# Pre-norm rework: token scaling moved ahead of the transposes that build the h tiles, in the conv mixer, FFN and GLA layers

A Trainium2 kernel in Tile, reviewed for correctness before it was run.

## The reference

~~~python
import jax, jax.numpy as jnp
from jax import lax
import numpy as np
D_MODEL = 2048
BATCH = 1
SEQ = 256
DEPTH = 2
CHUNK = 64
N_MIXERS = 4
EPS = 1e-6
N_MOD = 6
CONV_WIDTH = 31
GLA_HEADS = 4
GLA_DK = D_MODEL // (2 * GLA_HEADS)
GLA_DV = D_MODEL // GLA_HEADS
GLA_GATE_RANK = 16
GLA_GATE_TEMP = 16.0
RET_HEADS = 8
RET_DK = D_MODEL // RET_HEADS
RET_DV = 2 * RET_DK
ROPE_BASE = 10000.0
SGU_CHUNK = 128
SGU_HEADS = 8
SGU_WIDTH = 2 * D_MODEL
SGU_HEAD_DIM = SGU_WIDTH // SGU_HEADS
FFN_HIDDEN = 5632
FFN_CONV_WIDTH = 3
GLA_IN = 2 * GLA_HEADS * GLA_DK + 2 * GLA_HEADS * GLA_DV + GLA_GATE_RANK
RET_IN = 2 * RET_HEADS * RET_DK + 2 * RET_HEADS * RET_DV
kernel_name = 'hybrid_streaming_encoder_interleaved'
def _n_uses(m):
    return (DEPTH - m + N_MIXERS - 1) // N_MIXERS
def _rms(x):
    x32 = x.astype(jnp.float32)
    return x32 * lax.rsqrt(jnp.mean(jnp.square(x32), axis=-1, keepdims=True) + EPS)
def _rms_norm(x, g):
    return (_rms(x) * g.astype(jnp.float32)).astype(x.dtype)
def _layer_norm(x, g, b):
    x32 = x.astype(jnp.float32)
    mu = jnp.mean(x32, axis=-1, keepdims=True)
    var = jnp.mean(jnp.square(x32 - mu), axis=-1, keepdims=True)
    y = (x32 - mu) * lax.rsqrt(var + EPS) * g.astype(jnp.float32) + b.astype(jnp.float32)
    return y.astype(x.dtype)
def _causal_dwconv(x, w, b):
    k = w.shape[0]
    xp = jnp.pad(x, ((0, 0), (k - 1, 0), (0, 0)))
    y = lax.conv_general_dilated(xp, w[:, None, :].astype(x.dtype), (1,), 'VALID',
                                 dimension_numbers=('NWC', 'WIO', 'NWC'),
                                 feature_group_count=x.shape[-1])
    return y + b
def _to_chunks(t):
    B, L, H, d = t.shape
    return t.reshape(B, L // CHUNK, CHUNK, H, d).transpose(1, 0, 3, 2, 4)
def _from_chunks(t):
    nC, B, H, C, d = t.shape
    return t.transpose(1, 0, 3, 2, 4).reshape(B, nC * C, H, d)
def _rotary(t, pos):
    half = t.shape[-1] // 2
    inv_freq = ROPE_BASE ** (-jnp.arange(half, dtype=jnp.float32) / half)
    ang = pos.astype(jnp.float32)[:, None] * inv_freq
    cos = jnp.cos(ang)[None, :, None, :]
    sin = jnp.sin(ang)[None, :, None, :]
    t1, t2 = t[..., :half], t[..., half:]
    return jnp.concatenate([t1 * cos - t2 * sin, t1 * sin + t2 * cos], axis=-1)
def _conv_module(h, w_in, dw_w, dw_b, ln_g, ln_b, w_out):
    a, gate = jnp.split(h @ w_in, 2, axis=-1)
    z = _causal_dwconv(a * jax.nn.sigmoid(gate), dw_w, dw_b)
    z = jax.nn.silu(_layer_norm(z, ln_g, ln_b))
    return z @ w_out
def _gla_mixer(h, w_in, w_gate, b_gate, norm_g, w_out):
    B, L, _ = h.shape
    f32 = jnp.float32
    hk, hv = GLA_HEADS * GLA_DK, GLA_HEADS * GLA_DV
    q, k, v, r, g_low = jnp.split(h @ w_in, [hk, 2 * hk, 2 * hk + hv, 2 * hk + 2 * hv], axis=-1)
    log_a = jax.nn.log_sigmoid((g_low @ w_gate + b_gate).astype(f32)) / GLA_GATE_TEMP
    q = _to_chunks(q.astype(f32).reshape(B, L, GLA_HEADS, GLA_DK)) * GLA_DK ** -0.5
    k = _to_chunks(k.astype(f32).reshape(B, L, GLA_HEADS, GLA_DK))
    v = _to_chunks(v.astype(f32).reshape(B, L, GLA_HEADS, GLA_DV))
    b = jnp.cumsum(_to_chunks(log_a.reshape(B, L, GLA_HEADS, GLA_DK)), axis=3)
    b_last = b[..., -1:, :]
    e_pos, e_neg = jnp.exp(b), jnp.exp(-b)
    q_fwd, k_fwd = q * e_pos, k * e_neg
    q_bwd, k_bwd = q * e_neg, k * e_pos
    s_fwd = jnp.einsum('nbhtd,nbhsd->nbhts', q_fwd, k_fwd)
    s_bwd = jnp.einsum('nbhtd,nbhsd->nbhts', q_bwd, k_bwd)
    causal = jnp.tril(jnp.ones((CHUNK, CHUNK), dtype=bool))
    scores = jnp.where(causal, s_fwd, s_bwd)
    o_intra = jnp.einsum('nbhts,nbhsv->nbhtv', scores, v)
    k_state = k * jnp.exp(b_last - b)
    decay = jnp.exp(b_last[..., 0, :])
    def step(state, xs):
        q_c, k_c, v_c, d_c = xs
        o = jnp.einsum('bhtd,bhdv->bhtv', q_c, state)
        state = state * d_c[..., None] + jnp.einsum('bhsd,bhsv->bhdv', k_c, v_c)
        return state, o
    state0 = jnp.zeros((B, GLA_HEADS, GLA_DK, GLA_DV), f32)
    _, o_inter = lax.scan(step, state0, (q_fwd, k_state, v, decay))
    o = _rms(_from_chunks(o_intra + o_inter)) * norm_g.astype(f32)
    o = o.reshape(B, L, hv).astype(h.dtype) * jax.nn.silu(r)
    return o @ w_out
def _retention_mixer(h, w_in, w_out):
    B, L, _ = h.shape
    f32 = jnp.float32
    hk, hv = RET_HEADS * RET_DK, RET_HEADS * RET_DV
    q, k, v, g = jnp.split(h @ w_in, [hk, 2 * hk, 2 * hk + hv], axis=-1)
    pos = jnp.arange(L)
    q = _rotary(q.astype(f32).reshape(B, L, RET_HEADS, RET_DK), pos)
    k = _rotary(k.astype(f32).reshape(B, L, RET_HEADS, RET_DK), pos) * RET_DK ** -0.5
    v = v.astype(f32).reshape(B, L, RET_HEADS, RET_DV)
    q, k, v = _to_chunks(q), _to_chunks(k), _to_chunks(v)
    log_g = jnp.log1p(-jnp.exp2(-5.0 - jnp.arange(RET_HEADS, dtype=f32)))
    idx = jnp.arange(CHUNK, dtype=f32)
    d_intra = jnp.exp(log_g[:, None, None] * jnp.abs(idx[:, None] - idx[None, :]))
    q_in = q * jnp.exp(log_g[:, None] * (idx + 1.0))[:, :, None]
    k_in = k * jnp.exp(log_g[:, None] * (CHUNK - 1.0 - idx))[:, :, None]
    chunk_decay = jnp.exp(log_g * CHUNK)[None, :, None, None]
    scores = jnp.einsum('nbhtd,nbhsd->nbhts', q, k) * d_intra
    o_intra = jnp.einsum('nbhts,nbhsv->nbhtv', scores, v)
    def step(state, xs):
        q_c, k_c, v_c = xs
        o = jnp.einsum('bhtd,bhdv->bhtv', q_c, state)
        state = state * chunk_decay + jnp.einsum('bhsd,bhsv->bhdv', k_c, v_c)
        return state, o
    state0 = jnp.zeros((B, RET_HEADS, RET_DK, RET_DV), f32)
    _, o_inter = lax.scan(step, state0, (q_in, k_in, v))
    o = _rms(_from_chunks(o_intra + o_inter))
    o = o.reshape(B, L, hv).astype(h.dtype) * jax.nn.silu(g)
    return o @ w_out
def _sgu_mixer(h, w_in, ln_g, ln_b, w_s, b_s, w_out):
    B, L, _ = h.shape
    u, v = jnp.split(jax.nn.gelu(h @ w_in, approximate=False), 2, axis=-1)
    v = _layer_norm(v, ln_g, ln_b).reshape(B, L // SGU_CHUNK, SGU_CHUNK, SGU_HEADS, SGU_HEAD_DIM)
    p = jnp.arange(SGU_CHUNK)
    mask = (p[None, :] // CHUNK) <= (p[:, None] // CHUNK)
    w = jnp.where(mask[None], w_s, 0)
    sv = jnp.einsum('hij,bnjhd->bnihd', w, v) + b_s.T[None, None, :, :, None]
    return (u * sv.reshape(B, L, SGU_WIDTH)) @ w_out
def _conv_ffn(h, w_in, conv_w, conv_b, w_out):
    a, b = jnp.split(h @ w_in, 2, axis=-1)
    a = _causal_dwconv(a, conv_w, conv_b)
    return (jax.nn.silu(a) * b) @ w_out
def setup_inputs(seed: int = 0) -> dict:
    key = jax.random.key(seed)
    ks = iter(jax.random.split(key, 32))
    f32 = jnp.float32
    def nrm(shape, scale):
        return jax.random.normal(next(ks), shape, f32) * scale
    D, F = D_MODEL, FFN_HIDDEN
    nA, nB, nC, nD = (_n_uses(m) for m in range(N_MIXERS))
    return {
        'x': nrm((BATCH, SEQ, D), 1.0),
        'c': nrm((BATCH, D), 1.0),
        'ada_w': nrm((DEPTH, D, N_MOD * D), 0.5 * D ** -0.5),
        'ada_b': nrm((DEPTH, N_MOD * D), 0.02),
        'norm_g': 1.0 + nrm((DEPTH, 4, D), 0.05),
        'ffn_w_in': nrm((DEPTH, D, 2 * F), D ** -0.5),
        'ffn_conv_w': nrm((DEPTH, FFN_CONV_WIDTH, F), FFN_CONV_WIDTH ** -0.5),
        'ffn_conv_b': nrm((DEPTH, F), 0.02),
        'ffn_w_out': nrm((DEPTH, F, D), F ** -0.5),
        'cm_w_in': nrm((nA, D, 2 * D), D ** -0.5),
        'cm_dw_w': nrm((nA, CONV_WIDTH, D), CONV_WIDTH ** -0.5),
        'cm_dw_b': nrm((nA, D), 0.02),
        'cm_ln_g': 1.0 + nrm((nA, D), 0.05),
        'cm_ln_b': nrm((nA, D), 0.05),
        'cm_w_out': nrm((nA, D, D), D ** -0.5),
        'gla_w_in': nrm((nB, D, GLA_IN), D ** -0.5),
        'gla_w_gate': nrm((nB, GLA_GATE_RANK, GLA_HEADS * GLA_DK), GLA_GATE_RANK ** -0.5),
        'gla_b_gate': nrm((nB, GLA_HEADS * GLA_DK), 0.1),
        'gla_norm_g': 1.0 + nrm((nB, GLA_DV), 0.05),
        'gla_w_out': nrm((nB, GLA_HEADS * GLA_DV, D), (GLA_HEADS * GLA_DV) ** -0.5),
        'ret_w_in': nrm((nC, D, RET_IN), D ** -0.5),
        'ret_w_out': nrm((nC, RET_HEADS * RET_DV, D), (RET_HEADS * RET_DV) ** -0.5),
        'sgu_w_in': nrm((nD, D, 2 * SGU_WIDTH), D ** -0.5),
        'sgu_ln_g': 1.0 + nrm((nD, SGU_WIDTH), 0.05),
        'sgu_ln_b': nrm((nD, SGU_WIDTH), 0.05),
        'sgu_w_s': nrm((nD, SGU_HEADS, SGU_CHUNK, SGU_CHUNK), SGU_CHUNK ** -0.5),
        'sgu_b_s': 1.0 + nrm((nD, SGU_HEADS, SGU_CHUNK), 0.1),
        'sgu_w_out': nrm((nD, SGU_WIDTH, D), SGU_WIDTH ** -0.5),
    }
def reference(x, c, ada_w, ada_b, norm_g, ffn_w_in, ffn_conv_w, ffn_conv_b, ffn_w_out,
              cm_w_in, cm_dw_w, cm_dw_b, cm_ln_g, cm_ln_b, cm_w_out,
              gla_w_in, gla_w_gate, gla_b_gate, gla_norm_g, gla_w_out,
              ret_w_in, ret_w_out,
              sgu_w_in, sgu_ln_g, sgu_ln_b, sgu_w_s, sgu_b_s, sgu_w_out):
    B, L, D = x.shape
    c_act = jax.nn.silu(c)
    for i in range(DEPTH):
        m, j = i % N_MIXERS, i // N_MIXERS
        mod = (c_act @ ada_w[i] + ada_b[i]).reshape(B, N_MOD, 1, D)
        shift_m, scale_m, gate_m = mod[:, 0], mod[:, 1], mod[:, 2]
        shift_f, scale_f, gate_f = mod[:, 3], mod[:, 4], mod[:, 5]
        h = _rms_norm(x, norm_g[i, 0]) * (1.0 + scale_m) + shift_m
        if m == 0:
            y = _conv_module(h, cm_w_in[j], cm_dw_w[j], cm_dw_b[j], cm_ln_g[j], cm_ln_b[j], cm_w_out[j])
        elif m == 1:
            y = _gla_mixer(h, gla_w_in[j], gla_w_gate[j], gla_b_gate[j], gla_norm_g[j], gla_w_out[j])
        elif m == 2:
            y = _retention_mixer(h, ret_w_in[j], ret_w_out[j])
        else:
            y = _sgu_mixer(h, sgu_w_in[j], sgu_ln_g[j], sgu_ln_b[j], sgu_w_s[j], sgu_b_s[j], sgu_w_out[j])
        x = x + gate_m * _rms_norm(y, norm_g[i, 1])
        h = _rms_norm(x, norm_g[i, 2]) * (1.0 + scale_f) + shift_f
        y = _conv_ffn(h, ffn_w_in[i], ffn_conv_w[i], ffn_conv_b[i], ffn_w_out[i])
        x = x + gate_f * _rms_norm(y, norm_g[i, 3])
    return x
_drawn_inputs = setup_inputs
def setup_inputs(seed=0):
    import zlib
    import numpy as np
    out = dict(_drawn_inputs(seed))
    spreads = {}
    factors = {'ffn_conv_b': 7.492,
     'cm_dw_b': 3.849,
     'cm_ln_g': 2.767,
     'cm_ln_b': 2.882,
     'gla_b_gate': 4.272,
     'gla_norm_g': 4.15}
    for name, (base, spread) in spreads.items():
        noise = np.random.default_rng([zlib.crc32(name.encode()), seed]).standard_normal(out[name].shape)
        drawn = base * np.exp(spread * noise) if base else spread * noise
        out[name] = __import__('jax').numpy.asarray(drawn.astype(out[name].dtype))
    for name, factor in factors.items():
        out[name] = (out[name] * factor).astype(out[name].dtype)
    return out
~~~

## The kernel before

This version passed the check below.

Parts that the change does not touch are left out, as marked.

~~~python
from contextlib import ExitStack
import concourse.bass as bass
import concourse.tile as tile
from concourse import mybir
from concourse._compat import with_exitstack
F32 = mybir.dt.float32
F32R = mybir.dt.float32r
BF16 = mybir.dt.bfloat16
AF = mybir.ActivationFunctionType
ALU = mybir.AluOpType
P = 128
D = 2048
KT = D // P
T = 256
FH = 5632
NF = FH // P
CW = 31
FW = 3
CH = 64
EPS = 1e-6
SPLIT_FIRST = 200
PE_BLOCKS = (5, 7, 9, 11, 12, 13, 14, 15)
NA = 12
STEPS = ((0, 2, 0, 16), (2, 2, 0, 16), (4, 4, 0, 16), (8, 4, 0, 8), (12, 4, 0, 8), (8, 8, 8, 16))
ADA = ((2, 1, 1, 0), (3, 3, 2, 0), (1, 1, 1, 1, 1, 1, 1, 1), (3, 3, 2, 0), (1,) * 4, (1,) * 8)
COLS_CONV = 16
GLA_ORDER = [
# ... lines 28 to 36 left out
COLS_COUT = (0, 0, 0, 1), (1, 1, 1, 1), (1, 1, 0, 0), (0, 0, 0, 0)
ROWS_COUT = (0, 0, 0, 4), (2, 1, 2, 1), (2, 1, 2, 1), (0, 0, 0, 0)
GROUPS = ((0, 16), (16, 16), (32, 12))
C_NG = 0
C_AB = C_NG + 2 * 4 * KT
C_TAP = C_AB + 2 * 6 * KT
C_DWB = C_TAP
C_LNG = C_DWB + KT
C_LNB = C_LNG + KT
C_FW = C_LNB + KT
C_FB = C_FW + 2 * FW * NF
C_BG = C_FB + 2 * NF
C_GN = C_BG + 8
NPAR = C_GN + 4
class Stream:
    def __init__(self, tc, ctx, items, ada_row, ada_col, raw_bufs=4, split_bufs=4):
# ... lines 53 to 57 left out
        self.raw = ctx.enter_context(tc.tile_pool(name="raw", bufs=raw_bufs))
        self.parts = ctx.enter_context(tc.tile_pool(name="parts", bufs=split_bufs))
        self.cols = None
        self.ahead = raw_bufs
        self.loaded = 0
# ... lines 63 to 68 left out
        self.sums = []
        self.hold = None
        self.first = SPLIT_FIRST
        self.index = {it["key"]: i for i, it in enumerate(items)}
    def load(self, upto):
        while self.loaded < min(upto, len(self.items)):
            it = self.items[self.loaded]
            pool = self.cols if it["early"] else self.raw
            r = pool.tile([P, 2048], F32, tag="raw", name=f"raw{self.loaded}")
# ... lines 78 to 80 left out
    def _process(self, i):
# ... lines 82 to 90 left out
        for s in range(0, it["n"], w):
            if it["key"] in self.spare:
                pool, tag = self.spare[it["key"]][:2]
                hi, lo = (pool.tile([P, w], F32R, tag=tag, name=f"{a}{i}_{s}") for a in ("hi", "lo"))
            else:
                hi = self.parts.tile([P, w], F32R, tag="hi", name=f"hi{i}_{s}")
                lo = self.parts.tile([P, w], F32R, tag="lo", name=f"lo{i}_{s}")
            with self.tc.high_priority(self.first):
                a, v = self.hold[0 if s == 0 else 1] if self.hold else (None, None)
                with self.tc.issue_after(a.ins) if a else ExitStack():
                    nc.scalar.copy(hi[:, :w], r[:, s : s + w])
# ... lines 102 to 115 left out
    def run_to(self, n):
        while self.done < min(n, len(self.items)):
            self._process(self.done)
            self.done += 1
    def upto(self, key, finish=True):
        self.run_to(self.index[key] + 1)
        self.flush()
# ... lines 123 to 151 left out
def trunk_kernel(ctx: ExitStack, tc: tile.TileContext, x, cvec, ccol, adar, adac, adah, par, taps, wgate,
                 cin, cout, gin, gv, gout, fin, fout, out):
    nc = tc.nc
    V, A, G = nc.vector, nc.scalar, nc.gpsimd
    PS = bass.MemoryType.PSUM
    const = ctx.enter_context(tc.tile_pool(name="const", bufs=1))
    hpool = ctx.enter_context(tc.tile_pool(name="hpool", bufs=16))
    ypool = ctx.enter_context(tc.tile_pool(name="ypool", bufs=8))
    dram = ctx.enter_context(tc.tile_pool(name="dram", bufs=2, space=bass.MemoryType.DRAM))
    small = ctx.enter_context(tc.tile_pool(name="small", bufs=2))
    psum1 = ctx.enter_context(tc.tile_pool(name="psum1", bufs=1, space=PS))
    cc = const.tile([P, KT], F32, tag="cc", name="cc")
    nc.sync.dma_start(out=cc, in_=ccol)
    ones = const.tile([P, P], F32, tag="ones", name="ones")
    G.memset(ones, 1.0)
    epsb = const.tile([P, 1], F32, tag="epsb", name="epsb")
    G.memset(epsb, EPS)
    onec = const.tile([P, 1], F32, tag="onec", name="onec")
    G.memset(onec, 1.0)
    cz = const.tile([P, KT, 32], F32, tag="cz", name="cz")
    G.memset(cz, 0.0)
    A.activation(cz[:, :, 0], cc, AF.Silu)
    cb = const.tile([P, D], F32, tag="cb", name="cb")
    pr = const.tile([P, NPAR], F32, tag="pr", name="pr")
    ident = const.tile([P, P], F32, tag="ident", name="ident")
    G.memset(ident, 1.0)
    G.affine_select(out=ident, in_=ident, pattern=[[-1, P]], compare_op=ALU.is_equal, fill=0.0, base=0, channel_multiplier=1)
    mask32 = const.tile([P, 32], F32, tag="mask32", name="mask32")
    V.tensor_add(mask32, ident[:, :32], ident[:, 32:64])
    V.tensor_add(mask32, mask32, ident[:, 64:96])
    V.tensor_add(mask32, mask32, ident[:, 96:])
    X = [[const.tile([P, 512], F32, tag=f"x{t}{c}", name=f"x{t}{c}") for c in range(4)] for t in range(2)]
    mod = {(l, m): const.tile([P, KT], F32, tag=f"m{l}{m}", name=f"m{l}{m}") for l in range(2) for m in range(6)}
# ... lines 185 to 206 left out
    def put(e):
        s, kind, m, i = e
        k0, nk = STEPS[s][:2]
        if kind == "col":
            cols.insert(0, (0, m, k0, nk, i))
            fillc(1)
        else:
            rows.insert(0, (0, m, k0 + i))
            fill(1)
    cols += [(0, m, k, 4, i) for m in (2, 4) for k in range(0, KT, 4) for i in range(4)]
# ... lines 217 to 220 left out
    n = 0
    for s, (k0, nk, j0, j1) in enumerate(STEPS):
        for i in range((j1 - j0) * nk // 8):
            wblk(("cin", s, i), cin[n])
# ... lines 225 to 267 left out
    wblk(("g",), gin[32])
    gla_qkv(0)
    gla_qkv(1)
    gla_qkv(2)
    gla_r(0)
    gla_qkv(3)
    gla_r(1)
    gla_r(2)
    gla_r(3)
    for c in range(4):
        for i in range(4):
            wblk(("gout", c, i), gout[i, c])
    assert not rows
    rows += [(1, 5, k) for k in range(KT)]
    ffn_items(1)
    assert not rows
    def ada_row(key, r):
        _, l, m, k = key
        V.tensor_tensor_reduce(out=r, in0=r, in1=cb, scale=1.0, scalar=0.0, op0=ALU.mult, op1=ALU.add,
                               accum_out=mod[l, m][:, k : k + 1])
    def ada_col(key, r):
        _, l, m, k0, nk, i = key
        n = nk * P
        if i == 0:
            apool["t"] = psum1.tile([P, 512], F32, tag="ada", name=f"ada{l}{m}{k0}")[:, :n]
        ps = apool["t"]
        per = D // n
        for j in range(per):
            kt = per * i + j
            nc.tensor.matmul(ps[32 * (j % 4) : 32 * (j % 4) + 32], cz[:, kt], r[:, j * n : (j + 1) * n],
                             start=kt < 4, stop=kt >= KT - 4, tile_position=(0, 32 * (j % 4)))
        if i == KT // per - 1:
            trs = []
            for h in range(0, n, T):
                tr = small.tile([P, T], F32, tag="sq", name=f"adat{l}{m}{k0}{h}", bufs=3)
                V.transpose(out=tr, in_=ps[:, h : h + T])
                trs.append(tr.rearrange("p (c a i) -> p c a i", a=4, i=32))
            def sums():
                pt = apool["sums"](f"adas{l}{m}{k0}")
                for c, tr in enumerate(trs):
                    for a in range(4):
                        nc.tensor.matmul(pt[32 * a : 32 * a + 32, 2 * c : 2 * c + 2], mask32, tr[:, :, a, 0],
                                         start=True, stop=True, tile_position=(0, 32 * a))
                with tc.high_priority(SPLIT_FIRST):
                    V.tensor_add(mod[l, m][:, k0 : k0 + nk], pt[:, :nk], pc(C_AB + l * 96 + m * KT + k0, nk))
            st.sums.append(sums)
    apool = {}
    st = Stream(tc, ctx, items, ada_row, ada_col)
    early = ExitStack()
    st.cols = early.enter_context(tc.tile_pool(name="cols", bufs=4))
    st.load(1)
    for t in range(2):
        for c in range(4):
            nc.sync.dma_start(out=X[t][c], in_=x[t, :, c * 512 : (c + 1) * 512])
    nc.sync.dma_start(out=pr, in_=par)
    st.load(4)
    pp = {"ps": ctx.enter_context(tc.tile_pool(name="psum", bufs=6, space=PS))}
    def mm_blocks(keys, act, nk=KT):
        parts = [st.get(key, 1 if key is keys[-1] else 0) for key in keys]
        pss = [pp["ps"].tile([P, 2 * T], F32, tag="ps", name="ps_" + "_".join(map(str, key))) for key in keys]
        for k in range(nk):
            if isinstance(act, Later):
                act.need(k + 4)
            for ps, (hi, lo) in zip(pss, parts):
                nc.tensor.matmul(ps, hi(k * P), act[k], start=k == 0, stop=False)
                nc.tensor.matmul(ps[:, :T], lo(k * P), act[k][:, :T], start=False, stop=k == nk - 1)
        return pss
    def mm_block(key, act, nk=KT):
        return mm_blocks([key], act, nk)[0]
    def evac(ps, dst):
        t = small.tile([P, T], F32, tag="t", name="t", bufs=3)[: ps.shape[0]]
        A.copy(t, ps[:, T:])
        V.tensor_add(dst, ps[:, :T], t)
    def split(src, dst):
        A.copy(dst[:, :T], src)
        V.tensor_sub(dst[:, T:], src, dst[:, :T].bitcast(F32))
    def token_squares(src, ss, t, c):
        junk = small.tile([P, 512], BF16, tag="sq", name="junk", bufs=3)
        return A.activation(junk, src, AF.Square, accum_out=ss[t][:, c : c + 1])
    def new_sums(name):
        return [small.tile([P, 4], F32, tag=f"ss{t}", name=f"ss{name}{t}") for t in range(2)]
    def token_rstd(ss, name):
        r = small.tile([P, 1], F32, tag="tr", name="tr" + name)
        V.tensor_reduce(r, ss, mybir.AxisListType.X, ALU.add)
        A.activation(r, r, AF.Sqrt, bias=epsb, scale=1.0 / D)
        V.reciprocal(r, r)
        return r
    def warm(func, src):
        d = small.tile([P, 1], F32, tag="warm", name="warm")
        A.activation(d, src[:, :1], func, scale=0.0, bias=onec)
    def rstd_of(acc, n, name):
        r = small.tile([P, T], F32, tag="rstd", name=name, bufs=1)
        A.activation(r, acc, AF.Sqrt, bias=epsb, scale=1.0 / n)
        V.reciprocal(r, r)
        return r
    def add_bias(l, m):
        if ("row", l, m, 0) in st.index:
            st.upto(("row", l, m, KT - 1))
            V.tensor_add(mod[l, m], mod[l, m], pc(C_AB + l * 96 + m * KT, KT))
        else:
            st.upto(("col", l, m, KT - 4, 4, 3))
    def scale_gain(l, which, sc, a=0, n=KT):
        g = pc(C_NG + l * 64 + which * KT + a, n)
        V.scalar_tensor_tensor(mod[l, sc][:, a : a + n], mod[l, sc][:, a : a + n], 1.0, g, ALU.add, ALU.mult)
    def token_diag(ss, name):
        r = token_rstd(ss, name)
        dg = small.tile([P, P], F32, tag="dgx", name="dgx" + name, bufs=2)
        apool["dg"] = V.tensor_scalar_mul(dg, ident, r)
        return dg
    def h_tiles(l, which, sh, sc, dg, ks):
        hs = []
        for k0 in ks[::2]:
            ps = pp["ps"].tile([P, 2, T], F32, tag="ps", name=f"ps_h{l}{which}_{k0}")
            for k in (k0, k0 + 1):
                for t in range(2):
                    nc.tensor.matmul(ps[:, k - k0, t * P : (t + 1) * P], X[t][k // 4][:, (k % 4) * P : (k % 4 + 1) * P],
                                     dg[t], start=True, stop=True)
            for k in (k0, k0 + 1):
                n = ps[:, k - k0]
                h = hpool.tile([P, 2 * T], F32R, tag="h", name=f"h{l}{which}_{k}")
                f = small.tile([P, T], F32, tag="t", name="hn", bufs=3)
                a1, s1 = mod[l, sc][:, k : k + 1], mod[l, sh][:, k : k + 1]
                A.activation(h[:, :T], n, AF.Identity, bias=s1, scale=a1)
                if k % 2:
                    A.activation(f, n, AF.Identity, bias=s1, scale=a1)
                else:
                    V.tensor_scalar(f, n, a1, s1, ALU.mult, ALU.add)
                V.tensor_sub(h[:, T:], f, h[:, :T].bitcast(F32))
                hs.append(h)
        return hs
    def pre_norm(l, which, sh, sc, dg):
        add_bias(l, sh)
        add_bias(l, sc)
        scale_gain(l, which, sc)
        st.prepare(1, 0)
        st.hold = (None, apool["x"]), (apool["sq"], apool["dg"])
        st.prepare(2, 0)
        st.hold = None
        return Later(lambda k: h_tiles(l, which, sh, sc, dg, range(k, k + 2)))
    def gate_rows(l, which, gate, room=None):
        add_bias(l, gate)
        V.tensor_mul(mod[l, gate], mod[l, gate], pc(C_NG + l * 64 + which * KT, KT))
        row = dram.tile([KT, P], F32, tag="row", name=f"row{l}{which}")
        with nc.allow_non_contiguous_dma("2048 numbers"):
            G.dma_start(out=row.rearrange("k p -> p k"), in_=mod[l, gate])
        gs = []
        for c in range(4):
            g = room[c].rearrange("p (a b) -> p a b", b=P) if room else hpool.tile([P, 4, P], F32, tag="h", name=f"g{l}{which}{c}")
            G.dma_start(out=g, in_=row[4 * c : 4 * c + 4].unsqueeze(0).to_broadcast([P, 4, P]))
            gs.append(g.rearrange("p a b -> p (a b)"))
        return gs
    def token_products(pv, t, parts, act, kt, nk):
        hi, lo = parts
        wh, wl = hi(kt % 4 * 512, 512), lo(kt % 4 * 512, 512)
        ah = act[kt][:, t * P : (t + 1) * P]
        al = act[kt][:, T + t * P : T + (t + 1) * P]
        nc.tensor.matmul(pv, ah, wh, start=kt == 0, stop=False)
        nc.tensor.matmul(pv, ah, wl, start=False, stop=False)
        nc.tensor.matmul(pv, al, wh, start=False, stop=kt == nk - 1)
    def mm_tokens(key, act, nk, each, last=False):
        pv = [pp["ps"].tile([P, 512], F32, tag="ps", name="ps_" + "_".join(map(str, key)) + f"_{t}") for t in range(2)]
        if last:
            n = nk // 4
            parts = [st.get(key + (i,), 0 if i == n - 1 else 1) for i in range(n)]
            for t in range(2):
                for kt in range(nk):
                    token_products(pv[t], t, parts[kt // 4], act, kt, nk)
                each(t, pv[t])
            return
        for i in range(nk // 4):
            parts = st.get(key + (i,), 1)
            for kk in range(4):
                for t in range(2):
                    token_products(pv[t], t, parts, act, 4 * i + kk, nk)
        for t in range(2):
            each(t, pv[t])
    def keep_clock(src, tag="ada"):
        pool = psum1 if tag == "ada" else pp["ps"]
        ps = pool.tile([P, 512], F32, tag=tag, name="clock")
        nc.tensor.matmul(ps[:, : src.shape[-1]], ident, src, start=True, stop=True)
    def post_norm(l, which, t, ss, ys, last=False):
        if t and not last:
            for c in range(2):
                keep_clock(ys[t, c])
        r = token_rstd(ss[t], f"y{l}{which}{t}")
        sx = new_sums(f"x{l}{which}{t}")
        if t and not last:
            keep_clock(ys[t, 3])
        for c in range(4):
            apool["x"] = V.scalar_tensor_tensor(X[t][c], ys[t, c], r, X[t][c], ALU.mult, ALU.add)
            if last:
                nc.sync.dma_start(out=out[t, :, c * 512 : (c + 1) * 512], in_=X[t][c])
            else:
                token_squares(X[t][c], sx, t, c)
                if t:
                    keep_clock(X[t][c])
        return None if last else token_diag(sx[t], f"x{l}{which}{t}")
    def proj_out(name, act, l, which, gate, room=None):
        ss = new_sums(f"y{l}{which}")
        ys, dg, gs = {}, {}, []
        for c in range(4):
            def each(t, pv):
                if not gs:
                    gs.extend(gate_rows(l, which, gate, room))
                y = ypool.tile([P, 512], F32, tag="y", name=f"y{l}{which}_{t}{c}")
                V.tensor_mul(y, pv, gs[c])
                apool["sq"] = token_squares(pv, ss, t, c)
                ys[t, c] = y
                if c == 0 and t == 1:
                    warm(AF.Sqrt, y)
                if c == 3:
                    dg[t] = post_norm(l, which, t, ss, ys)
            mm_tokens((name, c), act, KT, each, c == 3)
        return dg
    def conv_mixer(l):
        with early as cx:
            st.ahead = 8
            cm = cx.enter_context(tc.tile_pool(name="cm", bufs=2))
            tp = cm.tile([P, KT * (CW + 32)], F32, tag="tp", name="tp", bufs=1)
            nc.sync.dma_start(out=tp, in_=taps)
            ss = new_sums("in")
            for t in range(2):
                for c in range(4):
                    token_squares(X[t][c], ss, t, c)
            dg = [token_diag(ss[t], f"in{t}") for t in range(2)]
            hs = []
            Y, zs = {}, {}
            on_dve, on_pe, ready, order = [], [], [], []
            zps = [cm.tile([P, 32 + T], F32, tag=f"zp{i}", name=f"zp{i}", bufs=1) for i in range(2)]
            for zp in zps:
                G.memset(zp[:, :32], 0.0)
            def step_tiles(s):
                k0, nk = STEPS[s][:2]
                if nk == 4:
                    V.tensor_add(mod[l, 0][:, k0 : k0 + nk], mod[l, 0][:, k0 : k0 + nk], pc(C_AB + l * 96 + k0, nk))
                scale_gain(l, 0, 1, k0, nk)
                return h_tiles(l, 0, 0, 1, dg, range(k0, k0 + nk))
            added, squared = [], []
            mean_a = cm.tile([P, T], F32, tag="mean", name="mean_a", bufs=1)
            part_a = cm.tile([P, T], F32, tag="part", name="part_a", bufs=1)
            def squares(j):
                n = len(squared)
                if n == 0:
                    acc["v"] = psum1.tile([P, T], F32, tag="acc", name="acc_v")
                sq = small.tile([P, T], F32, tag="sq", name=f"sq{j}", bufs=3)
                V.tensor_sub(sq, zs[j], mean_a)
                A.activation(sq, sq, AF.Square)
                nc.tensor.matmul(acc["v"], ones, sq, start=n == 0, stop=n == KT - 1)
                squared.append(j)
            acc = {}
            def mean_add(j):
                n = len(added)
                if n in (0, NA):
                    acc["m"] = (psum1 if n == 0 else pp["ps"]).tile([P, 2 * T], F32, tag="acc" if n == 0 else "ps", name=f"acc_m{n}")[:, :T]
                nc.tensor.matmul(acc["m"], ones, zs[j], start=n in (0, NA), stop=n in (NA - 1, KT - 1))
                added.append(j)
                if n == NA - 1:
                    A.activation(mean_a, acc["m"], AF.Copy, scale=1.0 / (NA * P))
                    V.tensor_scalar_mul(part_a, mean_a, NA / KT - 1.0)
                if n >= NA - 1:
                    for i in added[len(squared) :]:
                        squares(i)
            def tap(j, s):
                c = j * CW + CW - 1 - s
                return tp[:, c : c + 1]
            def gather(j, ps, last):
                if j not in Y:
                    pool, tag = (hpool, "h") if j < 8 else (ypool, "y")
                    Y[j] = pool.tile([P, 2, T], F32, tag=tag, name=f"pair{j}")
                    A.copy(Y[j], ps)
                    return
                V.tensor_add(Y[j], Y[j], ps)
                if last:
                    g = small.tile([P, T], F32, tag="t", name="g", bufs=3)
                    A.activation(g, Y[j][:, 1], AF.Sigmoid)
                    zs[j] = z = Y[j][:, 1]
                    zp = Y[j][:, 0]
                    V.tensor_mul(zp, zp, g)
                    if j in PE_BLOCKS:
                        on_pe.append((j, zp, z))
                    else:
                        A.activation(z, zp, AF.Identity, bias=pc(C_DWB + j), scale=tap(j, 0))
                        on_dve.append((j, zp, z))
            def taps_dve():
                while on_dve:
                    two = on_dve[:2]
                    del on_dve[:2]
                    for s in range(1, CW):
                        for j, zp, z in two:
                            V.scalar_tensor_tensor(z[:, s:], zp[:, : T - s], tap(j, s), z[:, s:], ALU.mult, ALU.add)
                            yield None
                    for j, _, _ in two:
                        yield j
            def conv(gen, taps, n):
                for _ in range(n):
                    j = next(gen[0], -1)
                    if j == -1:
                        gen[0] = taps()
                        j = next(gen[0], -1)
                        if j == -1:
                            return
                    if j is not None:
                        ready.append(j)
            def taps_pe():
                while on_pe:
                    j, zc, z = on_pe.pop(0)
                    zp = zps[len(order) % 2]
                    order.append(j)
                    A.copy(zp[:, 32:], zc)
                    zr = cm.tile([P, 4, 28 + T], F32, tag="zr", name="zr")
                    for b in range(4):
                        pr4 = pp["ps"].tile([P, 512], F32, tag="ps", name=f"ps_late{j}_{b}")[:, : 28 + T]
                        for i in range(4):
                            nc.tensor.matmul(pr4[32 * i : 32 * i + 32], ident[:, 32 * b : 32 * b + 32], zp[:, 4 - i : 32 + T - i],
                                             start=True, stop=True, tile_position=(0, 32 * i))
                        A.copy(zr[:, b], pr4)
                        yield None
                    ps = pp["ps"].tile([P, 2 * T], F32, tag="ps", name=f"ps_conv{j}")[:, :T]
                    c0 = KT * CW + j * 32
                    w = tp[:, c0 : c0 + 32].rearrange("p (j a) -> p a j", a=8)
                    for a in range(8):
                        if a % 4 == 0:
                            zt = cm.tile([P, 4, 4, 32], F32, tag="zt", name="zt", bufs=2)
                            if a == 0:
                                V.tensor_mul(zt, w[:, a : a + 4].unsqueeze(3).to_broadcast([P, 4, 4, 32]),
                                             mask32.unsqueeze(1).unsqueeze(1).to_broadcast([P, 4, 4, 32]))
                            else:
                                for b in range(16):
                                    A.activation(zt[:, b // 4, b % 4], mask32, AF.Copy, scale=w[:, a + b // 4, b % 4 : b % 4 + 1])
                        for b in range(4):
                            nc.tensor.matmul(ps[32 * b : 32 * b + 32], zt[:, a % 4, b], zr[:, b, 28 - 4 * a : 28 - 4 * a + T],
                                             start=a == 0, stop=a == 7, tile_position=(0, 32 * b))
                        yield None
                    A.activation(z, ps, AF.Identity, bias=pc(C_DWB + j))
                    yield j
            dve, pe = [taps_dve()], [taps_pe()]
            apool["sums"] = lambda name: psum1.tile([P, 2 * T], F32, tag="acc", name=name)
# ... lines 605 to 608 left out
            for s, (k0, nk, j0, j1) in enumerate(STEPS):
                per, end = 8 // nk, (j1 - j0) * nk // 8 - 1
                for i in range(end + 1):
# ... lines 612 to 616 left out
                    for j in range(j0 + per * i, j0 + per * i + per):
                        ps = pp["ps"].tile([P, 2, T], F32, tag="ps", name=f"ps_cin{s}_{j}")
                        for b in range(2):
                            for k in range(nk):
                                o = ((j % per * 2 + b) * nk + k) * P
                                ah, al = hs[k][:, :T], hs[k][:, T:]
                                nc.tensor.matmul(ps[:, b], hi(o), ah, start=k == 0, stop=False)
                                nc.tensor.matmul(ps[:, b], hi(o), al, start=False, stop=False)
                                nc.tensor.matmul(ps[:, b], lo(o), ah, start=False, stop=k == nk - 1)
                        gather(j, ps, k0 + nk == KT)
                    if k0 + nk == KT:
                        conv(dve, taps_dve, 8)
                hs, before = (before + hs if s == 4 else after), hs
            apool["sums"] = lambda name: pp["ps"].tile([P, 2 * T], F32, tag="ps", name=name)
# ... lines 631 to 643 left out
            mu = cm.tile([P, T], F32, tag="mu", name="mu", bufs=1)
            V.tensor_add(mu, mean_a, part_a)
            A.activation(part_a, part_a, AF.Square)
            r = small.tile([P, T], F32, tag="rstd", name="r_ln", bufs=1)
# ... lines 648 to 655 left out
            for j in range(KT):
                V.tensor_mul(zs[j], zs[j], r)
                A.activation(zs[j], zs[j], AF.Silu, bias=pc(C_LNB + j), scale=pc(C_LNG + j))
                u = hpool.tile([P, 2 * T], F32R, tag="h", name=f"uc{j}")
                split(zs[j], u)
                us.append(u)
            room = [cm.tile([P, 4 * (28 + T)], F32, tag="zr", name=f"gs{i}") for i in range(2)]
            room = [r[:, a * 512 : (a + 1) * 512] for r in room for a in range(2)]
            for i in (1, 2):
                st.spare["cout", 3, i] = st.cols, "raw", D
            dg = proj_out("cout", us, l, 1, 2, room)
            st.ahead = 4
        pp["u"] = ctx.enter_context(tc.tile_pool(name="upool", bufs=16))
        return dg
    def ffn(l, dg, last):
        hs = pre_norm(l, 2, 3, 4, dg)
        ss = new_sums(f"y{l}3")
        ys, dg = {}, {}
        with tc.tile_pool(name="ff", bufs=2) as ff:
            for g, (p0, np_) in enumerate(GROUPS):
                us = []
                for j in range(p0, p0 + np_):
# ... lines 678 to 681 left out
                    a = ff.tile([P, T], F32, tag="a", name="a")
                    evac(pa, a)
                    cv = ff.tile([P, T], F32, tag="cv", name="cv")
# ... lines 685 to 691 left out
                    b = ff.tile([P, T], F32, tag="b", name="b")
                    evac(pb, b)
                    V.tensor_mul(b, b, cv)
                    u = pp["u"].tile([P, 2 * T], F32R, tag="u", name=f"u{l}_{j}")
# ... lines 696 to 700 left out
                for c in range(4):
                    def each(t, pv):
                        if g == 0:
                            ys[t, c] = ypool.tile([P, 512], F32, tag="y", name=f"yf{l}_{t}{c}")
                            A.copy(ys[t, c], pv)
                            return
                        V.tensor_add(ys[t, c], ys[t, c], pv)
                        if g == len(GROUPS) - 1:
                            apool["sq"] = token_squares(ys[t, c], ss, t, c)
                            if c == 0 and t == 1:
                                warm(AF.Sqrt, ys[1, c])
                            V.tensor_mul(ys[t, c], ys[t, c], gs[c])
                            if c == 3:
                                dg[t] = post_norm(l, 3, t, ss, ys, last)
                    end = g == len(GROUPS) - 1 and c == 3
                    mm_tokens(("fo", l, g, c), us, np_, each, end)
        return dg
    def gla_mixer(l, dg):
        hs = pre_norm(l, 0, 0, 1, dg)
        with tc.tile_pool(name="gl", bufs=1) as gl:
            mask = gl.tile([P, P], F32, tag="mask", name="mask")
# ... lines 722 to 729 left out
            def queries_keys(h):
                qt = ypool.tile([P, 2 * T], F32, tag="y", name=f"q{h}")
                kt = ypool.tile([P, 2 * T], F32, tag="y", name=f"k{h}")
                for b in range(2):
                    ps = q00 if h == b == 0 else mm_block(("q", h, b), hs)
                    q[h, b] = qt[:, b * T : (b + 1) * T]
                    t = small.tile([P, T], F32, tag="t", name="t", bufs=3)
# ... lines 737 to 742 left out
            def values(h):
                def each(t, pv):
                    v[h, t] = ypool.tile([P, 512], F32, tag="y", name=f"v{h}{t}")
                    A.copy(v[h, t], pv)
                mm_tokens(("v", h), hs, KT, each)
            def after(key):
                return tc.issue_after(apool[key].ins) if key in apool else ExitStack()
            def decays(h):
                gw = free[:16, T:]
                nc.sync.dma_start(out=gw, in_=wgate[:, h * T : (h + 1) * T])
                zs, es, bls = [], [], []
                for b in range(2):
                    n = f"{h}{b}"
                    ps = pp["ps"].tile([P, 2 * T], F32, tag="ps", name="pz" + n)
                    nc.tensor.matmul(ps[:, :T], gw[:, b * P : (b + 1) * P], glow, start=True, stop=True)
                    z = gl.tile([P, T], F32, tag=f"z{b}", name="z" + n, bufs=2)
                    A.activation(z, ps[:, :T], AF.Identity, bias=pc(C_BG + 2 * h + b))
                    e = gl.tile([P, T], F32, tag=f"ep{b}", name="ep" + n, bufs=2)
# ... lines 761 to 763 left out
                with after("silu"):
                    for e in es:
                        A.activation(e, e, AF.Exp)
                    for e in es:
                        apool["exp"] = A.activation(e, e, AF.Ln, bias=onec)
                for b in range(2):
                    z, e = zs[b], es[b]
# ... lines 771 to 773 left out
                    bl = gl.tile([P, 4], F32, tag=f"bl{b}", name=f"bl{h}{b}", bufs=2)
# ... lines 775 to 777 left out
            def factors(h, zs, es, bls):
                qf, kf, qb, kb, KB, KC, KD, KF = ({} for _ in range(8))
                for b in range(2):
                    n = f"{h}{b}"
                    z, e, bl = zs[b], es[b], bls[b]
                    dec = gl.tile([P, 4], F32, tag=f"dec{b}", name="dec" + n)
                    A.activation(dec, bl, AF.Exp)
                    ex = small.tile([P, T], F32, tag="sq", name="ex" + n, bufs=3)
# ... lines 786 to 788 left out
                    en = gl.tile([P, T], F32, tag=f"en{b}", name="en" + n)
                    A.activation(en, z, AF.Exp, scale=-1.0 / 16)
                    apool["exp"] = A.activation(e, z, AF.Exp, scale=1.0 / 16)
                    V.tensor_mul(z, q[h, b], en)
                    V.tensor_mul(q[h, b], q[h, b], e)
# ... lines 794 to 796 left out
                    for d, tag in ((KB, "KB"), (KC, "KC"), (KD, "KD"), (KF, "KF")):
                        d[b] = gl.tile([P, P], F32, tag=f"{tag}{b}", name=tag + n)
# ... lines 799 to 806 left out
            def scores(h, qf, kf, qb, kb, KB, KC, KD, KF):
                pf = pp["ps"].tile([P, 512], F32, tag="ps", name=f"pf{h}")
                pb = pp["ps"].tile([P, 512], F32, tag="ps", name=f"pb{h}")
# ... lines 810 to 817 left out
                for c, s, w in jobs:
                    o = c * CH if s == 0 else T + (c - 2) * CH
                    for b in range(2):
                        nc.tensor.matmul(pf[:, o : o + CH], w(b), qf[b][:, c * CH : (c + 1) * CH], start=b == 0, stop=b == 1)
                for s in range(2):
                    for b in range(2):
                        nc.tensor.matmul(pb[:, s * P : (s + 1) * P], kb[b][:, s * P : (s + 1) * P],
                                         qb[b][:, s * P : (s + 1) * P], start=b == 0, stop=b == 1)
                S = gl.tile([P, T + P], F32, tag="S", name=f"S{h}")
# ... lines 827 to 832 left out
            def outputs(h, S):
                for i in range(4):
                    o = i * P
                    po = pp["ps"].tile([P, 512], F32, tag="ps", name=f"po{h}{i}")
                    nc.tensor.matmul(po[:, :T], v[h, 0][:, o : o + P], S[:, :T], start=True, stop=False)
                    nc.tensor.matmul(po[:, P:T], v[h, 1][:, o : o + P], S[:, T:], start=False, stop=True)
                    ot = gl.tile([P, T], F32, tag=f"ot{i}", name=f"ot{h}{i}")
                    of[h, i] = ot
                    V.tensor_copy(ot, po[:, :T])
                    sq = small.tile([P, T], F32, tag="sq", name=f"sqo{h}{i}", bufs=3)
# ... lines 843 to 848 left out
            def norm(h):
                acc = psum1.tile([P, T], F32, tag="acc", name=f"acco{h}")
                nc.tensor.matmul(acc, ones, squares[h], start=True, stop=True)
                rstd = rstd_of(acc, 512, f"ro{h}")
                for i in range(4):
                    V.scalar_tensor_tensor(of[h, i], of[h, i], pc(C_GN + i), rstd, ALU.mult, ALU.mult)
            def gate(h, i):
                ps = mm_block(("r", h, i), hs)
                r[h, i] = gl.tile([P, T], F32, tag="sr", name=f"sr{h}{i}", bufs=4)
                evac(ps, r[h, i])
                with after("exp"):
                    apool["silu"] = A.activation(r[h, i], r[h, i], AF.Silu)
            def gated(h, i):
                V.tensor_mul(r[h, i], r[h, i], of[h, i])
                u = pp["u"].tile([P, 2 * T], F32R, tag="u", name=f"o{h}{i}")
# ... lines 864 to 891 left out
        with tc.tile_pool(name="go", bufs=8) as go:
            st.spare["gout", 3, 1] = hpool, "h", 512
            st.spare["gout", 3, 2] = go, "go", 512
            return proj_out("gout", us, l, 1, 2)
    dg = conv_mixer(0)
    dg = ffn(0, dg, False)
    dg = gla_mixer(1, dg)
    ffn(1, dg, True)
_DRAM = [
    ("x", (2, P, D)), ("cvec", (1, D)), ("ccol", (P, KT)),
# ... lines 902 to 905 left out
def program():
    import concourse.bacc as _bacc
    nc = _bacc.Bacc("TRN2", target_bir_lowering=False, num_devices=1)
    args = [nc.dram_tensor(f"in_{n}", s, F32, kind="ExternalInput").ap() for n, s in _DRAM]
    args.append(nc.dram_tensor("out_0_dram", (2, P, D), F32, kind="ExternalOutput").ap())
# ... lines 911 to 913 left out
def layout(inp):
# ... lines 915 to 934 left out
    ci = np.stack([ci[:KT], ci[KT:]], axis=1).reshape(KT, 2, P, KT, P)
    ci = [ci[j0:j1, :, :, k0 : k0 + nk].reshape(-1, 8 // nk, 2, P, nk, P).transpose(0, 3, 1, 2, 4, 5).reshape(-1, P, D)
          for k0, nk, j0, j1 in STEPS]
    ah = g["ada_w"][0].reshape(2, 8, P, 6, 8, T)[:, :, :, 1::-1, :2].transpose(3, 4, 0, 2, 1, 5)
    wr = np.concatenate([gw[:, :2048], gw[:, 4096:6160], np.zeros((D, 112), gw.dtype)], axis=1)
# ... lines 940 to 954 left out
~~~

## The change

The pre-norm used to build diag(rstd) per token half and multiply raw `X` by it on the PE, which normalised and transposed in one fp32 matmul. The new code scales the tokens on the Vector engine into separate tiles (`token_normed`), and `h_tiles` then uses plain PE transposes against `ident`. After a projection, the finished `ys` tiles are reused to hold the scaled tokens. At the kernel's start, where no `ys` exist yet, eight tiles come from `ypool`.

~~~diff
--- before.py
+++ after.py
@@ -368,21 +368,22 @@
             st.upto(("col", l, m, KT - 4, 4, 3))
     def scale_gain(l, which, sc, a=0, n=KT):
         g = pc(C_NG + l * 64 + which * KT + a, n)
         V.scalar_tensor_tensor(mod[l, sc][:, a : a + n], mod[l, sc][:, a : a + n], 1.0, g, ALU.add, ALU.mult)
-    def token_diag(ss, name):
+    def token_normed(t, ss, xs, name):
         r = token_rstd(ss, name)
-        dg = small.tile([P, P], F32, tag="dgx", name="dgx" + name, bufs=2)
-        apool["dg"] = V.tensor_scalar_mul(dg, ident, r)
-        return dg
+        for c in range(4):
+            i = V.tensor_scalar_mul(xs[c], X[t][c], r)
+            if c == 0:
+                apool["dg"] = i
+        return xs
     def h_tiles(l, which, sh, sc, dg, ks):
         hs = []
         for k0 in ks[::2]:
             ps = pp["ps"].tile([P, 2, T], F32, tag="ps", name=f"ps_h{l}{which}_{k0}")
             for k in (k0, k0 + 1):
                 for t in range(2):
-                    nc.tensor.matmul(ps[:, k - k0, t * P : (t + 1) * P], X[t][k // 4][:, (k % 4) * P : (k % 4 + 1) * P],
-                                     dg[t], start=True, stop=True)
+                    nc.tensor.transpose(ps[:, k - k0, t * P : (t + 1) * P], dg[t][k // 4][:, (k % 4) * P : (k % 4 + 1) * P], ident)
             for k in (k0, k0 + 1):
                 n = ps[:, k - k0]
                 h = hpool.tile([P, 2 * T], F32R, tag="h", name=f"h{l}{which}_{k}")
                 f = small.tile([P, T], F32, tag="t", name="hn", bufs=3)
@@ -460,9 +461,9 @@
             else:
                 token_squares(X[t][c], sx, t, c)
                 if t:
                     keep_clock(X[t][c])
-        return None if last else token_diag(sx[t], f"x{l}{which}{t}")
+        return None if last else token_normed(t, sx[t], [ys[t, c] for c in range(4)], f"x{l}{which}{t}")
     def proj_out(name, act, l, which, gate, room=None):
         ss = new_sums(f"y{l}{which}")
         ys, dg, gs = {}, {}, []
         for c in range(4):
@@ -488,9 +489,9 @@
             ss = new_sums("in")
             for t in range(2):
                 for c in range(4):
                     token_squares(X[t][c], ss, t, c)
-            dg = [token_diag(ss[t], f"in{t}") for t in range(2)]
+            dg = [token_normed(t, ss[t], [ypool.tile([P, 512], F32, tag="y", name=f"xs{t}{c}") for c in range(4)], f"in{t}") for t in range(2)]
             hs = []
             Y, zs = {}, {}
             on_dve, on_pe, ready, order = [], [], [], []
             zps = [cm.tile([P, 32 + T], F32, tag=f"zp{i}", name=f"zp{i}", bufs=1) for i in range(2)]
~~~

## The check

The check is the build for the chip, then a run in the instruction-level simulator with its race detector on. The run must end, and the outputs must be finite and agree with the reference within bounds. The ways it can end:

A. it passes
B. a data race: two accesses to the same memory (SBUF, PSUM or DRAM) that nothing orders, a PSUM bank conflict among them
C. a semaphore race: a wait that different increments can meet, or an increment or clear that is not ordered with a wait and can change what the wait sees
D. deadlock or hang: instructions wait on each other for ever, whether the build finds the cycle, the simulator stops, or the run times out
E. NaN or inf turns up in an output or on the way
F. wrong values: finite, but they differ from the reference by more than the check allows
G. a read of memory that was never written or still holds another tile's data, or an access out of bounds
H. the build refuses the kernel: no space, an operand or instruction that the hardware rules do not allow, or a check of the builder such as low-precision accumulation
I. the chip stops the program with an error

## The review, before the run

**Slots of `ypool` in `conv_mixer` (highest risk).** The pool is `tile_pool(name="ypool", bufs=8)`, all under tag `"y"`. The new line allocates `ypool.tile([P, 512], F32, tag="y", name=f"xs{t}{c}")` for 2 × 4 = 8 tiles and writes them at once. All eight slots are then taken. Tile `xs[t][c]` is read by the transposes for k = 4c..4c+3, through `dg[t][k // 4]`, and is released only after the last of these.

The other user of the tag while these tiles are alive is `gather`: `pool, tag = (hpool, "h") if j < 8 else (ypool, "y")`. Step 0 is `(0, 2, 0, 16)`, so its j runs over 0..15 and it wants eight `"y"` slots for `Y[8]`..`Y[15]`. In the old version the pool was empty at that point.

What frees the slots, and when:
- Step 0's own h tiles cover k = 0, 1, which completes no xs tile.
- Step 1's h tiles cover k = 2, 3. After them xs00 and xs10 are free, so `Y[8]` and `Y[9]` can be placed.
- xs01 and xs11 need k = 4..7, which are step 2's h tiles. The line `hs, before = (before + hs if s == 4 else after), hs` indicates that the next step's tiles are built one step ahead. Step 2's tiles are therefore built while step 1 runs, in an omitted line.

**PSUM then closes a cycle.** `pp["ps"]` has `bufs=6`. Each `ps_cin0_j` is held until `A.copy(Y[j], ps)` runs. With `Y[10]`..`Y[15]` unplaced, `ps_cin0_10`..`ps_cin0_15` hold exactly six banks. The transposes for k = 4..7 need `"ps"` tiles (`ps_h00_4` first) that come later in the same tag's order, behind these six and probably behind step 1's `ps_cin1_*`. So:
- `Y[10]` waits for xs01 or xs11 to be released.
- That release waits for the transposes of k = 4..7.
- Those transposes wait for a PSUM slot.
- That slot waits for the copy into `Y[10]`.

Reordering of ready work does not help, because tiles of one tag get their slots in code order. If step 1's tiles are issued only after `ps_cin0_13`, the cycle closes even earlier, at `Y[8]`. Building tiles two steps ahead would free only two more slots, and `Y[12]`..`Y[15]` would then wait for k = 8..15.

**Reuse of `ys` in `post_norm`.** `V.tensor_scalar_mul(xs[c], X[t][c], r)` overwrites `ys[t, c]` after its last reads, the residual `scalar_tensor_tensor` and `keep_clock`. Tracked WAR dependencies order these. The eight slots stay held until the next layer's `Later` tiles are built, which happens inside the first block product. The next `"y"` tiles (`yf`, `q`, `k`, `v`) come after that, so no cycle arises there.

**`hpool`.** Eight Y tiles plus step tiles of 4 + 4 make 16, as before.

**Transposes.** Input, `ident` and PSUM output are all fp32 and 128×128. Each `ps_h` tile is 2 × 256 fp32 = 2 KiB, one bank, which fits the one-bank rule of the Trainium skill's "PSUM — Partial Sum Buffer". Nothing accumulates across the four regions, so shared bank bits do no harm.

**Layout and numerics.** Token p scaled by `r[p]` and then transposed equals the old product with diag(r). `X` keeps the unscaled residual. `r` is [P, 1] fp32, a legal pointer scalar. Every `xs` element is written before it is read.

**`apool["dg"]`.** It still holds a Vector instruction, now the c = 0 scaling of the last t, so `issue_after` in `st.hold` stays valid and points backwards.

**SBUF space.** No pool grows, and the `dgx` tag disappears.

**Semaphores and races.** All are generated from tracked accesses; none is hand-written.

The least trusted place is the `xs{t}{c}` allocation against `Y[8]`..`Y[15]`. The slot cycle should be found at build time.

Chances: A 4%, B 1%, C 0%, D 90%, E 0%, F 1%, G 2%, H 2%, I 0%.

Forecast: D

## The result

The version deadlocked.

~~~text
DeadlockException: Deadlock detected!
Tile zt_3027 (needed by I-3028, InstTensorTensor from kernel.py::593) is waiting for a slot of tag 'zt' (without tag= or offset=, a tile's tag is its name) of pool 'cm' (bufs=2); all of that tag's slots are held by zt_2909, zt_2951.
Tile pair10_521 (needed by I-522, InstTensorCopy from kernel.py::538) is waiting for a slot of tag 'y' of pool 'ypool' (bufs=8); all of that tag's slots are held by pair8_491, pair9_506, xs01_165, xs02_166, xs03_167, xs11_177, xs12_178, xs13_179.
Tile ps_cin1_0_656 (needed by I-657, InstMatmult from kernel.py::624) is waiting for a slot of tag 'ps' of pool 'psum' (bufs=6); all of that tag's slots are held by ps_cin0_10_508, ps_cin0_11_523, ps_cin0_12_580, ps_cin0_13_595, ps_cin0_14_610, ps_cin0_15_625.
Tile hi20_0_730 (needed by I-732, InstTensorCopy from kernel.py::101) is waiting for a slot of tag 'hi' of pool 'parts' (bufs=4); all of that tag's slots are held by hi12_0_550, hi12_1024_554, hi16_0_648, hi16_1024_652.
Tile raw28_800 (needed by I-801, InstDMACopy from kernel.py::78) is waiting for a slot of tag 'raw' of pool 'raw' (bufs=4); all of that tag's slots are held by raw20_640, raw23_646, raw24_722, raw26_726.
Tile adat0212256_3061 (needed by I-3062, InstStreamTranspose from kernel.py::303) is waiting for a slot of tag 'sq' of pool 'small' (bufs=3); all of that tag's slots are held by adat02120_3059, adat0280_2870, adat028256_2872.
Tile ada040_3129 (needed by I-3130, InstMatmult from kernel.py::297) is waiting for a slot of tag 'ada' of pool 'psum1' (bufs=1); all of that tag's slots are held by ada0212_2874.
Tile raw84_2931 (needed by I-2932, InstDMACopy from kernel.py::78) is waiting for a slot of tag 'raw' of pool 'cols' (bufs=4); all of that tag's slots are held by raw80_2724, raw81_2726, raw82_2862, raw83_2864.
If the tiles on a line above must be live at the same time, raise bufs= for their tag or give some of them another tag.
  line 952, in kernel: nc = program()
  line 912, in program: with tile.TileContext(nc) as tc:
~~~

## The repair

A later version passed the same check. Against the failing version:

~~~diff
--- before.py
+++ after.py
@@ -369,26 +369,26 @@
     def scale_gain(l, which, sc, a=0, n=KT):
         g = pc(C_NG + l * 64 + which * KT + a, n)
         V.scalar_tensor_tensor(mod[l, sc][:, a : a + n], mod[l, sc][:, a : a + n], 1.0, g, ALU.add, ALU.mult)
     def token_normed(t, ss, xs, name):
         r = token_rstd(ss, name)
         for c in range(4):
             i = V.tensor_scalar_mul(xs[c], X[t][c], r)
             if c == 0:
                 apool["dg"] = i
-        return xs
+        return lambda k: xs[k // 4][:, (k % 4) * P : (k % 4 + 1) * P]
     def h_tiles(l, which, sh, sc, dg, ks):
         hs = []
         for k0 in ks[::2]:
             ps = pp["ps"].tile([P, 2, T], F32, tag="ps", name=f"ps_h{l}{which}_{k0}")
             for k in (k0, k0 + 1):
                 for t in range(2):
-                    nc.tensor.transpose(ps[:, k - k0, t * P : (t + 1) * P], dg[t][k // 4][:, (k % 4) * P : (k % 4 + 1) * P], ident)
+                    nc.tensor.transpose(ps[:, k - k0, t * P : (t + 1) * P], dg[t](k), ident)
             for k in (k0, k0 + 1):
                 n = ps[:, k - k0]
                 h = hpool.tile([P, 2 * T], F32R, tag="h", name=f"h{l}{which}_{k}")
                 f = small.tile([P, T], F32, tag="t", name="hn", bufs=3)
                 a1, s1 = mod[l, sc][:, k : k + 1], mod[l, sh][:, k : k + 1]
                 A.activation(h[:, :T], n, AF.Identity, bias=s1, scale=a1)
                 if k % 2:
                     A.activation(f, n, AF.Identity, bias=s1, scale=a1)
                 else:
@@ -484,19 +484,26 @@
         with early as cx:
             st.ahead = 8
             cm = cx.enter_context(tc.tile_pool(name="cm", bufs=2))
             tp = cm.tile([P, KT * (CW + 32)], F32, tag="tp", name="tp", bufs=1)
             nc.sync.dma_start(out=tp, in_=taps)
             ss = new_sums("in")
             for t in range(2):
                 for c in range(4):
                     token_squares(X[t][c], ss, t, c)
-            dg = [token_normed(t, ss[t], [ypool.tile([P, 512], F32, tag="y", name=f"xs{t}{c}") for c in range(4)], f"in{t}") for t in range(2)]
+            rs = [token_rstd(ss[t], f"in{t}") for t in range(2)]
+            two = {}
+            def normed(t, k):
+                if k % 2 == 0:
+                    two[t] = small.tile([P, 2 * P], F32, tag="sq", name=f"xs{t}{k}", bufs=3)
+                    V.tensor_scalar_mul(two[t], X[t][k // 4][:, (k % 4) * P : (k % 4 + 2) * P], rs[t])
+                return two[t][:, k % 2 * P : (k % 2 + 1) * P]
+            dg = [lambda k, t=t: normed(t, k) for t in range(2)]
             hs = []
             Y, zs = {}, {}
             on_dve, on_pe, ready, order = [], [], [], []
             zps = [cm.tile([P, 32 + T], F32, tag=f"zp{i}", name=f"zp{i}", bufs=1) for i in range(2)]
             for zp in zps:
                 G.memset(zp[:, :32], 0.0)
             def step_tiles(s):
                 k0, nk = STEPS[s][:2]
                 if nk == 4:
~~~

## Which parts matter

Each of these was run through the same check:

- the repair without its part at lines 493 to 493 (from `dg = [token_normed(t, ss[t], [ypool.tile([P, 512], F32, tag="y", name=`) of the failing version: deadlocked, as before

## Why

**The fault.** This line gives the scaled tokens of the conv mixer eight slots of `ypool`:

`dg = [token_normed(t, ss[t], [ypool.tile([P, 512], F32, tag="y", name=f"xs{t}{c}") ...`

The pool has `bufs=8`, and `gather` takes the same tag for j ≥ 8 (`(hpool, "h") if j < 8 else (ypool, "y")`). Step 0 is `(0, 2, 0, 16)`, so it wants eight more `"y"` tiles, `Y[8]` to `Y[15]`. That is sixteen demands on eight slots. Before the change, `Y[8]` to `Y[15]` were the only claim on the tag there in the printed code: the transposes read `X`, in `const`, and a diagonal in `small`.

An `xs{t}{c}` tile is free only after the transposes of k = 4c to 4c+3 for that t. The message shows how far this got. `xs00` and `xs10` are gone from the holders, so k = 0..3 was done, and `pair8` and `pair9` took their places.

**The cycle, in code order.**
1. `xs01_165` and `xs11_177` come first and hold slots. Their last readers are the transposes of k = 4..7.
2. `ps_cin0_10_508` holds a bank. `A.copy(Y[j], ps)` should empty it into `pair10_521`, which comes later than the xs tiles and waits for a `"y"` slot.
3. `ps_cin0_11` to `ps_cin0_15` take their banks after that and cannot be emptied either. With `ps_cin0_10` they are six tiles, the whole `bufs=6` of `psum`.
4. `ps_cin1_0_656` comes after all of these and waits for a `"ps"` slot.
5. The PSUM tile for the transposes of k = 4, 5 also needs tag `"ps"`. It is not printed. First writes within a tag follow code order and `ps_cin1_0` is named as the waiter, so it must lie behind `ps_cin1_0`.

So `pair10` waits for `xs01` or `xs11`, which wait for transposes without a bank. The banks are held by products that wait for `pair10` and the five pairs after it.

The other waiters (`hi20`, `raw28`, `raw84`, `zt_3027`, `adat0212256`, `ada040`) all have higher numbers than `pair10_521`. They look like a queue behind the cycle. The message does not show each link, for instance why `hi12_0_550` is still held. The repaired version passes with no `bufs=` raised for their tags.

**The repair.** The part at line 493 decides. It keeps only the two `[P, 1]` factors in `rs`. `normed` scales two k-blocks at a time into a `small` tile of tag `"sq"`, `bufs=3`. Such a tile lives only for one `h_tiles` pair, with one per t, so a pair needs two at once. It has 256 fp32 numbers, the size of the other `"sq"` tiles, so the tag does not grow. `ypool` is again left to `Y[8]` to `Y[15]`. This is a cure: the long-lived claim on `ypool` is gone, and the same scaled values still reach the transposes.

The run without this part deadlocked as before. The remaining hunks, the lambda returned by `token_normed` and the call `dg[t](k)`, are therefore only the interface it needs. The new part without them was not run; from the code it would fail, because the old `h_tiles` indexes `dg[t]`.

The rest of the change is not at fault. The repair keeps the transposes against `ident` and the reuse of `ys` in `post_norm`, and it passes. Raising `bufs=` of `ypool` to 16 would also remove the competition, at 16 KiB more per partition; whether that fits is not run.

## On a chip

The build refuses the program, so there is nothing to load and no chip run is shown. The cycle is real in the code's slot assignment, not an excess of caution in the checker: the same waits on a chip could never be met, which the Trainium skill's "Debugging Trainium Hangs" lists among the kernel-level causes of a hang.

## The review in hindsight

The review was right in letter and in cause. The deciding step was to add the new eight `"y"` tiles to the eight that `gather` already wanted, and then to ask which transposes release each one. That gave `Y[8]` and `Y[9]` placed and `Y[10]` stuck. The second count, six unplaced pairs against six `"ps"` banks, turned a shortage into a cycle. The message prints exactly these holders.

It had to infer where the omitted lines build the step tiles. It worked from the `before, after` line and also gave the case where step 1's tiles come later. The message settles it for the first case, since `pair8` and `pair9` hold slots.

One aside is incomplete: "Building tiles two steps ahead would free only two more slots, and `Y[12]`..`Y[15]` would then wait for k = 8..15." Four waiting pairs would hold only four of the six banks, so that wait is not yet shown to close a cycle. The count of banks used for the main case was not repeated there. The forecast rested on the main case.

## What to carry to other kernels

When a change puts a new tile into an existing pool and tag, list every other user of that tag while the new tile is alive, and name the instruction that releases it. Then check whether that instruction needs a slot, often a PSUM bank, that is held by whoever waits for the new tile's slot. If a value is needed only a piece at a time, make each piece just before its use in a short-lived tile, as the repair does, rather than keeping the whole in slots that others need.
